# A change to a kernel

A Trainium2 kernel in Tile. Each change is traced through the code before it is run; then its result is given, and at the end why.

## The inputs

From the reference program:

~~~python
D_MODEL = 1024
BATCH = 1
SEQ = 256
DEPTH = 1
PLE_DIM = 256
EPS = 1e-6
ROPE_THETA = 500000.0
RET_THETA = 10000.0
BLOCK_Q = 128
CHUNK = 128
N_BRANCH = 4
LRU_WIDTH = D_MODEL
LRU_BLOCKS = 16
LRU_BLOCK = LRU_WIDTH // LRU_BLOCKS
CONV_WIDTH = 4
LRU_C = 8.0
DIFF_HEADS = 8
DIFF_DH = D_MODEL // (2 * DIFF_HEADS)
DIFF_ROT = DIFF_DH // 4
MLA_HEADS = 8
MLA_NOPE = 128
MLA_ROPE = 64
MLA_V = 128
MLA_Q_LORA = 3 * D_MODEL // 8
MLA_KV_LORA = D_MODEL // 4
RET_HEADS = 8
RET_DK = 64
RET_DV = 128
D_FF = 4 * D_MODEL
IN_SIZES = (LRU_WIDTH, LRU_WIDTH,
            DIFF_HEADS * 2 * DIFF_DH, DIFF_HEADS * 2 * DIFF_DH, DIFF_HEADS * 2 * DIFF_DH,
            MLA_Q_LORA, MLA_KV_LORA, MLA_ROPE,
            RET_HEADS * RET_DK, RET_HEADS * RET_DK, RET_HEADS * RET_DV, RET_HEADS * RET_DV,
            N_BRANCH * D_MODEL)
IN_OFFSETS = tuple(sum(IN_SIZES[:j]) for j in range(1, len(IN_SIZES)))
N_IN = sum(IN_SIZES)
kernel_name = 'hybrid_gated_bidir_encoder'
~~~

The reference program's inputs, by name, type and shape:

~~~text
x: float32 [1, 256, 1024]
p: float32 [1, 1, 256, 256]
norm1_g: float32 [1, 1024]
w_in: float32 [1, 1024, 12992]
gate_b: float32 [1, 4, 1024]
conv_w: float32 [1, 4, 1024]
conv_b: float32 [1, 1024]
lru_wa: float32 [1, 2, 16, 64, 64]
lru_ba: float32 [1, 2, 1024]
lru_wx: float32 [1, 2, 16, 64, 64]
lru_bx: float32 [1, 2, 1024]
lru_lambda: float32 [1, 2, 1024]
diff_q_g: float32 [1, 64]
diff_k_g: float32 [1, 64]
diff_lam: float32 [1, 4, 64]
diff_sub_g: float32 [1, 128]
mla_qa_g: float32 [1, 384]
mla_wuq: float32 [1, 384, 1536]
mla_kva_g: float32 [1, 256]
mla_wukv: float32 [1, 256, 2048]
mla_q_g: float32 [1, 192]
mla_k_g: float32 [1, 192]
ret_gn_g: float32 [1, 128]
w_br_a: float32 [1, 1024, 1024]
w_br_b: float32 [1, 1024, 1024]
w_br_c: float32 [1, 1024, 1024]
w_br_d: float32 [1, 1024, 1024]
w_out: float32 [1, 1024, 1024]
norm2_g: float32 [1, 1024]
w_ff1: float32 [1, 1024, 4096]
w_ff2: float32 [1, 4096, 1024]
norm3_g: float32 [1, 1024]
w_ple_gate: float32 [1, 1024, 1024]
w_ple_proj: float32 [1, 256, 1024]
~~~

## The kernel

This version passes the check below.

~~~python
from contextlib import ExitStack
import concourse.bass as bass
import concourse.tile as tile
from concourse import mybir
from concourse.masks import make_identity
from concourse._compat import with_exitstack
F32 = mybir.dt.float32
F32R = mybir.dt.float32r
AF = mybir.ActivationFunctionType
ALU = mybir.AluOpType
AX = mybir.AxisListType
P = 128
S = 256
D = 1024
EPS = 1e-6
LAM_INIT = 0.8 - 0.6
N4, N2, NR = 13, 9, 5
O_AX, O_AG, O_BQ, O_BK, O_BV = 0, 1024, 2048, 3072, 4096
O_CQ, O_CKV, O_DQ, O_DK, O_DV, O_DG, O_G = 5120, 5504, 5824, 6336, 6848, 7872, 8896
def _plan():
    plan = []
    def A(name, k_rows, n0, nn, r0=0):
        for k0 in range(0, k_rows, 512):
            plan.append((name, r0 + k0, min(512, k_rows - k0), n0, nn, 'a'))
    def B(name, n0, nn):
        for c in range(n0, n0 + nn, 256):
            plan.append((name, 0, 1024, c, 256, 'b'))
    B('w_in', O_AX, 2048)
    for n0, nn in ((O_BQ, 3072), (O_DQ, 3072)):
        for c in range(n0, n0 + nn, 512):
            A('w_in', 1024, c, 512)
    A('w_in', 1024, O_CQ, 384)
    A('w_in', 1024, O_CKV, 320)
    for hp in range(4):
        A('mla_wuq', 384, 384 * hp, 384)
        A('mla_wukv', 256, 512 * hp, 512)
    B('w_in', O_G, 4096)
    for n in 'abcd':
        B('w_br_' + n, 0, 1024)
    for name, k_rows in (('w_out', 1024), ('w_ff2', 4096), ('w_ple_gate', 1024), ('w_ple_proj', 256)):
        for c in (0, 512):
            A(name, k_rows, c, 512)
    B('w_ff1', 0, 4096)
    return plan
def _offsets():
    offs, n = {}, 0
    for e in _plan():
        offs[e[:1] + e[1:2] + e[3:4]] = (n, e)
        n += e[2] * e[4]
    return offs, n
def _pack_weights(w):
    import numpy as np
    offs, n = _offsets()
    flat = np.empty(n, np.float32)
    for o, (name, r0, rows, n0, nn, mode) in offs.values():
        v = w[name][0][r0:r0 + rows, n0:n0 + nn].reshape(rows // P, P, nn)
        if mode == 'a':
            v = v.transpose(1, 0, 2)
        else:
            v = v.reshape(rows // P, P, nn // P, P).transpose(1, 2, 0, 3)
        flat[o:o + rows * nn] = v.reshape(-1)
    return flat
_COLS = (('norm1_g', 8), ('conv_w', 32), ('conv_b', 8), ('lru_ba', 16), ('lru_bx', 16), ('lru_lambda', 16),
         ('mla_qa_g', 3), ('mla_kva_g', 2), ('norm2_g', 8), ('norm3_g', 8), ('gate_b', 32), ('diff_sub_g', 1),
         ('ret_gn_g', 1), ('mla_q_g', 1), ('mla_k_g', 1), ('diff_q_g', 1), ('diff_k_g', 1))
_COL = {}
for _n, _k in _COLS:
    _COL[_n] = sum(_COL_k for _COL_n, _COL_k in _COLS[:len(_COL)])
N_COL = sum(k for _, k in _COLS)
O_GR, O_LAM, O_ROPE = N_COL, N_COL + 320, N_COL + 576
N_PAR = N_COL + 576 + 576
def _pack_params(w):
    import numpy as np
    out = np.empty((P, N_PAR), np.float32)
    for name, k in _COLS:
        v = np.asarray(w[name][0])
        if name in ('diff_q_g', 'diff_k_g'):
            v = np.concatenate([np.ones(16, np.float32), v[16:]] * 2)
        elif name in ('mla_q_g', 'mla_k_g'):
            v = v[:P]
        out[:, _COL[name]:_COL[name] + k] = v.reshape(k, P).T
    rows = []
    for dn, mn in (('diff_q_g', 'mla_q_g'), ('diff_k_g', 'mla_k_g')):
        d, m = np.asarray(w[dn][0])[:16], np.asarray(w[mn][0])[P:]
        rows += [d, m, d[8:], d[:8], m[32:], m[:32]]
    rows.append(np.asarray(w['diff_lam'][0]).reshape(-1))
    out[:, O_GR:O_ROPE] = np.concatenate(rows)[None, :]
    out[:, O_ROPE:] = _rope().reshape(2, P, 288).transpose(1, 0, 2).reshape(P, 576)
    return out
def _pack_lru(w):
    import numpy as np
    out = np.zeros((2, 2, P, 2, 4, P), np.float32)
    for y, name in enumerate(('lru_wa', 'lru_wx')):
        v = np.asarray(w[name][0]).reshape(2, 2, 4, 2, 64, 64)
        for e in range(2):
            out[:, :, 64 * e:64 * e + 64, y, :, 64 * e:64 * e + 64] = v[:, :, :, e].transpose(1, 0, 3, 2, 4)
    return out
def _rope():
    import numpy as np
    def tab(rot, theta):
        inv = np.float32(theta) ** (-np.arange(0, rot, 2, dtype=np.float32) / np.float32(rot))
        ang = np.arange(S, dtype=np.float32)[:, None] * inv.astype(np.float32)[None, :]
        c, s = np.cos(ang).astype(np.float32), np.sin(ang).astype(np.float32)
        return [c, c, -s, s]
    return np.concatenate(tab(16, 500000.0) + tab(64, 500000.0) + tab(64, 10000.0), axis=1).astype(np.float32)
def _decay():
    import numpy as np
    lg = np.log1p(-np.exp2(-5.0 - np.arange(8, dtype=np.float64)))
    i = np.arange(S, dtype=np.float64)
    dist = np.abs(i[:, None] - i[None, :]).reshape(2, P, S).transpose(1, 0, 2)
    return np.ascontiguousarray(np.exp(lg[None, :, None, None] * dist[:, None]).astype(np.float32))
def _pack(w):
    import numpy as np
    return {'x': np.asarray(w['x']), 'weights': _pack_weights(w), 'params': _pack_params(w), 'lru': _pack_lru(w),
            'pT': np.ascontiguousarray(np.asarray(w['p'])[0, 0].T.reshape(2, P, S).transpose(1, 0, 2)),
            'decay': _decay()}
@with_exitstack
def encoder_kernel(ctx: ExitStack, tc: tile.TileContext, a, out, dbg=None):
    nc = tc.nc
    MULT, ADD, SUB, MAX = ALU.mult, ALU.add, ALU.subtract, ALU.max
    const = ctx.enter_context(tc.tile_pool(name="const", bufs=1))
    ring = ctx.enter_context(tc.tile_pool(name="ring", bufs=4))
    psacc = ctx.enter_context(tc.tile_pool(name="psacc", bufs=4, space=bass.MemoryType.PSUM))
    psmm = ctx.enter_context(tc.tile_pool(name="psmm", bufs=4, space=bass.MemoryType.PSUM))
    small = ctx.enter_context(tc.tile_pool(name="small", bufs=4))
    def acc_bank():
        return psacc.tile([P, 512], F32, tag="acc", name="acc")
    def mm_bank():
        return psmm.tile([P, 512], F32, tag="mm", name="mm")
    def tt(o, x, y, op):
        nc.vector.tensor_tensor(out=o, in0=x, in1=y, op=op)
    def stt(o, x, s, y, op0, op1):
        nc.vector.scalar_tensor_tensor(out=o, in0=x, scalar=s, in1=y, op0=op0, op1=op1)
    def act(o, x, f, **kw):
        nc.scalar.activation(o, x, f, **kw)
    def mm(o, lhsT, rhs, start, stop):
        nc.tensor.matmul(o, lhsT=lhsT, rhs=rhs, start=start, stop=stop)
    def transpose(o, x):
        nc.tensor.transpose(o, x, ident[:x.shape[0], :x.shape[0]])
    def split(hi, lo, src):
        act(hi, src, AF.Copy)
        tt(lo, src, hi.bitcast(F32), SUB)
    def split_scaled(hi, lo, src, col):
        act(hi, src, AF.Copy, scale=col)
        stt(lo, src, col, hi.bitcast(F32), MULT, SUB)
    xs = const.tile([P, 2, D], F32, name="xs")
    for t in range(2):
        nc.sync.dma_start(xs[:, t, :], a['x'][0, t * P:(t + 1) * P, :])
    ident = const.tile([P, P], F32, name="ident")
    make_identity(nc, ident)
    eps = const.tile([P, 4], F32, name="eps")
    for j, v in enumerate((EPS, 64 * EPS, 192 * EPS, 1e-33)):
        nc.vector.memset(eps[:, j:j + 1], v)
    par = const.tile([P, N_PAR], F32, name="par")
    nc.sync.dma_start(par, a['params'])
    def c1(name, j=0):
        return par[:, _COL[name] + j:_COL[name] + j + 1]
    gr = par[:, O_GR:O_LAM].rearrange("p (j c w) -> p j c w", j=2, c=2)
    rope = par[:, O_ROPE:].rearrange("p (t w) -> p t w", t=2)
    lv = par[:, O_LAM:O_ROPE].rearrange("p (a b c) -> p a b c", a=2, b=2)
    rg = const.tile([P, 2, 2, 2, 80], F32, name="rg")
    for j in range(2):
        for cs in range(2):
            for o, w, r0 in ((0, 16, 16 * cs), (16, 64, 32 + 64 * cs)):
                g = gr[:, j, cs, o:o + w].unsqueeze(1).to_broadcast([P, 2, w])
                tt(rg[:, j, cs, :, o:o + w], rope[:, :, r0:r0 + w], g, MULT)
    lamp = const.tile([P, 2, 64], F32, name="lamp")
    tt(lamp, lv[:, :, 0, :], lv[:, :, 1, :], MULT)
    lams = const.tile([P, 4], F32, name="lams")
    nc.vector.tensor_reduce(out=lams[:, 0:2], in_=lamp, axis=AX.X, op=ADD)
    act(lams[:, 0:2], lams[:, 0:2], AF.Exp)
    stt(lams[:, 2:3], lams[:, 1:2], -LAM_INIT, lams[:, 0:1], ADD, SUB)
    neglam = lams[:, 2:3]
    subg = const.tile([P, 1], F32, name="subg")
    nc.vector.tensor_scalar(out=subg, in0=c1('diff_sub_g'), scalar1=1.0 - LAM_INIT, scalar2=None, op0=MULT)
    lamc = par[:, _COL['lru_lambda']:_COL['lru_lambda'] + 16]
    sp = const.tile([P, 2, 16], F32, name="sp")
    spt = const.tile([P, 4, 16], F32, name="spt")
    y_, s_, z_, q_ = (spt[:, j, :] for j in range(4))
    act(y_, lamc, AF.Abs)
    act(y_, y_, AF.Exp, scale=-1.0)
    nc.vector.tensor_scalar(out=s_, in0=y_, scalar1=2.0, scalar2=None, op0=ADD)
    nc.vector.reciprocal(s_, s_)
    tt(s_, s_, y_, MULT)
    tt(z_, s_, s_, MULT)
    nc.vector.tensor_scalar(out=q_, in0=z_, scalar1=1.0 / 19, scalar2=None, op0=MULT)
    for n in (17, 15, 13, 11, 9, 7, 5, 3):
        stt(q_, q_, 1.0 / n, z_, ADD, MULT)
    stt(q_, q_, 1.0, s_, ADD, MULT)
    nc.vector.tensor_scalar(out=y_, in0=lamc, scalar1=-1.0, scalar2=0.0, op0=MULT, op1=MAX)
    stt(y_, q_, 2.0, y_, MULT, ADD)
    nc.vector.tensor_scalar(out=sp[:, 0, :], in0=y_, scalar1=8.0, scalar2=None, op0=MULT)
    nc.vector.tensor_scalar(out=sp[:, 1, :], in0=y_, scalar1=-8.0, scalar2=None, op0=MULT)
    nhalf = const.tile([P, 16], F32, name="nhalf")
    nc.vector.memset(nhalf, -0.5)
    def rsqrt(v, scale, bias, e):
        nc.gpsimd.tensor_scalar(out=v, in0=v, scalar1=scale, scalar2=bias, op0=MULT, op1=ADD)
        nc.gpsimd.tensor_tensor(out=v, in0=v, in1=e, op=ALU.pow)
    def e2(n):
        return nhalf[:, :2 * n].rearrange("p (t n) -> p t n", t=2)
    xTh = const.tile([P, 8, S], F32R, name="xTh")
    xTl = const.tile([P, 8, S], F32R, name="xTl")
    def norm_to_T(src, gname, t, scratch):
        st = small.tile([P, 2], F32, tag="nst", name="nst")
        xn = scratch()
        act(xn, src, AF.Square, accum_out=st[:, 0:1])
        act(st[:, 1:2], st[:, 0:1], AF.Sqrt, scale=1.0 / D, bias=eps[:, 0:1])
        nc.vector.reciprocal(st[:, 1:2], st[:, 1:2])
        nc.vector.tensor_scalar(out=xn, in0=src, scalar1=st[:, 1:2], scalar2=None, op0=MULT)
        for k4 in range(2):
            ps = mm_bank()
            for k in range(4):
                transpose(ps[:, k * P:(k + 1) * P], xn[:, (4 * k4 + k) * P:(4 * k4 + k + 1) * P])
            for k in range(4):
                kk = 4 * k4 + k
                split_scaled(xTh[:, kk, t * P:(t + 1) * P], xTl[:, kk, t * P:(t + 1) * P],
                             ps[:, k * P:(k + 1) * P], c1(gname, kk))
    offs, _ = _offsets()
    def load(name, r0, n0):
        o, (_, _, rows, _, nn, mode) = offs[name, r0, n0]
        sz = rows * nn // P
        raw = ring.tile([P, 2048], F32, tag="raw", name="raw", bufs=3)
        nc.sync.dma_start(raw[:, :sz], a['weights'][o:o + rows * nn].rearrange("(p c) -> p c", c=sz))
        return raw
    def pieces(raw, o, n):
        hi = ring.tile([P, 1024], F32R, tag="hi", name="hi", bufs=NR)
        lo = ring.tile([P, 1024], F32R, tag="lo", name="lo", bufs=NR)
        split(hi[:, :n], lo[:, :n], raw[:, o:o + n])
        return hi, lo
    def a_mode(xh, xl, name, KT, n0, nn, toks=(0, 1)):
        ps = [acc_bank()[:, :nn] for _ in toks]
        for k0 in range(0, KT, 4):
            kc = min(4, KT - k0)
            with tc.high_priority():
                raw = load(name, k0 * P, n0)
            for p0 in range(0, kc, 2):
                kp = min(2, kc - p0)
                with tc.high_priority():
                    hi, lo = pieces(raw, p0 * nn, kp * nn)
                for o, t in zip(ps, toks):
                    ck = slice(t * P, (t + 1) * P)
                    for j in range(kp):
                        k = k0 + p0 + j
                        w = slice(j * nn, (j + 1) * nn)
                        mm(o, xh(k)[:, ck], hi[:, w], k == 0, False)
                        mm(o, xh(k)[:, ck], lo[:, w], False, False)
                        mm(o, xl(k)[:, ck], hi[:, w], False, k == KT - 1)
        return ps
    def b_mode(xh, xl, name, n0):
        ps = acc_bank().rearrange("p (f s) -> p f s", s=S)
        with tc.high_priority():
            raw = load(name, 0, n0)
        for f in range(2):
            with tc.high_priority():
                hi, lo = pieces(raw, f * 1024, 1024)
            for k in range(8):
                w = slice(k * P, (k + 1) * P)
                mm(ps[:, f, :], hi[:, w], xh(k), k == 0, False)
                mm(ps[:, f, :], hi[:, w], xl(k), False, False)
                mm(ps[:, f, :], lo[:, w], xh(k), False, k == 7)
        return ps
    W_in = 'w_in'
    xh = lambda k: xTh[:, k, :]
    xl = lambda k: xTl[:, k, :]
    with tc.tile_pool(name="br", bufs=1) as br:
        def tmp4(name, dt=F32):
            return br.tile([P, 1024], dt, tag="tmp4", name=name, bufs=N4)
        def tmp2(name, dt=F32):
            return br.tile([P, 512], dt, tag="tmp2", name=name, bufs=N2)
        for t in range(2):
            norm_to_T(xs[:, t, :], 'norm1_g', t, lambda: tmp4("xn"))
        merged = br.tile([P, 8, S], F32, name="merged")
        def yhl():
            yh = br.tile([P, 8, S], F32R, tag="yh", name="yh", bufs=1)
            yl = br.tile([P, 8, S], F32R, tag="yl", name="yl", bufs=1)
            return yh, yl
        def merge(i, yh, yl, wname):
            for f2 in range(4):
                g = br.tile([P, 2, S], F32, tag="gate", name="gate", bufs=2)
                ps = b_mode(xh, xl, W_in, O_G + i * D + f2 * 256)
                for f in range(2):
                    act(g[:, f, :], ps[:, f, :], AF.Sigmoid, bias=c1('gate_b', i * 8 + f2 * 2 + f))
                ps = b_mode(lambda k: yh[:, k, :], lambda k: yl[:, k, :], wname, f2 * 256)
                m = merged[:, 2 * f2:2 * f2 + 2, :]
                if i == 0:
                    tt(m, ps, g, MULT)
                else:
                    tt(g, ps, g, MULT)
                    tt(m, m, g, ADD)
        def a_in(f4):
            xc = tmp4("xc").rearrange("p (f s) -> p f s", s=S)
            for f2 in range(2):
                ps = b_mode(xh, xl, W_in, O_AX + f4 * 512 + f2 * 256)
                for f in range(2):
                    i = 2 * f2 + f
                    j = 4 * f4 + i
                    act(xc[:, i, :], ps[:, f, :], AF.Identity, scale=c1('conv_w', 16 + j), bias=c1('conv_b', j))
                    for w, o0, i0, n in ((0, 2, 0, 254), (1, 1, 0, 255), (3, 0, 1, 255)):
                        stt(xc[:, i, o0:o0 + n], ps[:, f, i0:i0 + n], c1('conv_w', 8 * w + j),
                            xc[:, i, o0:o0 + n], MULT, ADD)
            bds = []
            for d in range(2):
                b = tmp4("bd")
                nc.sync.dma_start(b, a['lru'][f4, d].rearrange("p y f n -> p (y f n)"))
                b = b.rearrange("p (y f n) -> p y f n", y=2, n=P)
                bds.append(b)
            return xc, bds
        def a_mix(f4, xc, bds, yh, yl):
            h0 = None
            for d in range(2):
                rr = tmp4("rr").rearrange("p (f s) -> p f s", s=S)
                ii = tmp4("ii").rearrange("p (f s) -> p f s", s=S)
                aa = tmp4("aa").rearrange("p (f s) -> p f s", s=S)
                for f2 in range(2):
                    for y, (dst, bn) in enumerate(((rr, 'lru_ba'), (ii, 'lru_bx'))):
                        ps = mm_bank().rearrange("p (f s) -> p f s", s=S)
                        for f in range(2):
                            mm(ps[:, f, :], bds[d][:, y, 2 * f2 + f, :], xc[:, 2 * f2 + f, :], True, True)
                        for f in range(2):
                            act(dst[:, 2 * f2 + f, :], ps[:, f, :], AF.Sigmoid,
                                bias=c1(bn, 8 * d + 4 * f4 + 2 * f2 + f))
                for j in range(4):
                    c = 8 * d + 4 * f4 + j
                    act(aa[:, j, :], rr[:, j, :], AF.Exp, scale=sp[:, 1, c:c + 1])
                    act(rr[:, j, :], rr[:, j, :], AF.Tanh, scale=sp[:, 0, c:c + 1])
                for f2 in range(2):
                    v = slice(2 * f2, 2 * f2 + 2)
                    sq = tmp2("sq").rearrange("p (f s) -> p f s", s=S)
                    act(sq, aa[:, v, :], AF.Square)
                    stt(rr[:, v, :], sq, 1.0, rr[:, v, :], ADD, MULT)
                tt(ii, ii, xc, MULT)
                act(rr, rr, AF.Sqrt, bias=eps[:, 3:4])
                tt(ii, ii, rr, MULT)
                first = 0 if d == 0 else S - 1
                nc.vector.memset(aa[:, :, first:first + 1], 0.0)
                ao, uo, ho = (x.rearrange("p f s -> p (f s)") for x in (aa, ii, rr))
                if d == 1:
                    ao, uo, ho = ao[:, ::-1], uo[:, ::-1], ho[:, ::-1]
                nc.vector.tensor_tensor_scan(out=ho, data0=ao, data1=uo, initial=0.0, op0=MULT, op1=ADD)
                if d == 0:
                    h0 = rr
            tt(rr, rr, h0, ADD)
            for f2 in range(2):
                ps = b_mode(xh, xl, W_in, O_AG + f4 * 512 + f2 * 256)
                gel = tmp2("gel").rearrange("p (f s) -> p f s", s=S)
                act(gel, ps, AF.Gelu_apprx_tanh)
                v = slice(2 * f2, 2 * f2 + 2)
                w = slice(4 * f4 + 2 * f2, 4 * f4 + 2 * f2 + 2)
                tt(gel, rr[:, v, :], gel, MULT)
                split(yh[:, w, :], yl[:, w, :], gel)
        def rope_rows(dst, src, C, Sn, half, shape):
            ta = tmp2("ropea")
            tb = tmp2("ropeb")
            n = 1
            for s in shape:
                n *= s
            if len(shape) == 3:
                ta, tb = (x[:, :n].rearrange("p (a b c) -> p a b c", a=shape[0], b=shape[1]) for x in (ta, tb))
            else:
                ta, tb = (x[:, :n].rearrange("p (a b) -> p a b", a=shape[0]) for x in (ta, tb))
            tt(ta, src, C, MULT)
            tt(tb[..., 0:half], src[..., half:2 * half], Sn[..., 0:half], MULT)
            tt(tb[..., half:2 * half], src[..., 0:half], Sn[..., half:2 * half], MULT)
            tt(dst, ta, tb, ADD)
        def pair_T(src):
            pt = mm_bank().rearrange("p (h s) -> p h s", s=S)
            for h in range(2):
                for t in range(2):
                    transpose(pt[:, h, t * P:(t + 1) * P], src(t, h))
            return pt
        def y_to_T(y, c, yh, yl, gcol):
            for h2 in range(2):
                pt = pair_T(lambda t, h: y[:, t, 2 * h2 + h, :])
                w = slice(4 * c + 2 * h2, 4 * c + 2 * h2 + 2)
                split_scaled(yh[:, w, :], yl[:, w, :], pt, gcol)
        def b_in(c):
            qT = tmp4("bqT").rearrange("p (h s) -> p h s", s=S)
            kT = tmp4("bkT").rearrange("p (h s) -> p h s", s=S)
            v = tmp4("bv").rearrange("p (t h e) -> p t h e", t=2, e=P)
            rq = None
            for j, (o0, dst) in enumerate(((O_BQ, qT), (O_BK, kT))):
                ps = a_mode(xh, xl, W_in, 8, o0 + 512 * c, 512)
                ss = small.tile([P, 2, 8], F32, tag=f"brs{j}", name="brs", bufs=2)
                xr = tmp4("bx").rearrange("p (t g e) -> p t g e", t=2, e=64)
                for t in range(2):
                    sq = tmp2("bsq")
                    act(sq, ps[t], AF.Square)
                    nc.vector.tensor_reduce(out=ss[:, t, :], in_=sq.rearrange("p (g e) -> p g e", e=64),
                                            axis=AX.X, op=ADD)
                    if j == 0:
                        act(xr[:, t], ps[t].rearrange("p (g e) -> p g e", e=64), AF.Copy)
                if j == 0:
                    rq = ss
                    rsqrt(ss, 1.0, 64 * EPS, e2(8))
                else:
                    rsqrt(ss, 1.0 / 64, EPS, e2(8))
                if j == 1:
                    for t in range(2):
                        tt(xr[:, t], ps[t].rearrange("p (g e) -> p g e", e=64),
                           ss[:, t, :].unsqueeze(2).to_broadcast([P, 8, 64]), MULT)
                xv = xr[:, :, :, 0:16]
                C = rg[:, j, 0, :, 0:16].unsqueeze(2).to_broadcast([P, 2, 8, 16])
                Sn = rg[:, j, 1, :, 0:16].unsqueeze(2).to_broadcast([P, 2, 8, 16])
                rope_rows(xv, xv, C, Sn, 8, (2, 8, 16))
                for h2 in range(2):
                    pt = pair_T(lambda t, h: xr[:, t, 4 * h2 + 2 * h:4 * h2 + 2 * h + 2, :]
                                .rearrange("p g e -> p (g e)"))
                    act(dst[:, 2 * h2:2 * h2 + 2, :], pt, AF.Copy, scale=c1(('diff_q_g', 'diff_k_g')[j]))
            ps = a_mode(xh, xl, W_in, 8, O_BV + 512 * c, 512)
            for t in range(2):
                act(v[:, t], ps[t].rearrange("p (h e) -> p h e", e=P), AF.Copy)
            return qT, kT, v, rq
        def b_mix(c, qT, kT, v, rq, yh, yl):
            y = tmp4("by").rearrange("p (t h e) -> p t h e", t=2, e=P)
            ss = small.tile([P, 2, 4], F32, tag="bss", name="bss", bufs=2)
            r1 = small.tile([P, 2, 4], F32, tag="br1", name="br1", bufs=2)
            for h in range(4):
                e = tmp4("be").rearrange("p (m t s) -> p m t s", t=2, m=2)
                sm = small.tile([P, 2, 2, 2], F32, tag="bsm", name="bsm")
                pm = [mm_bank().rearrange("p (t s) -> p t s", s=S) for _ in range(2)]
                for t in range(2):
                    for m in range(2):
                        w = slice(64 * m, 64 * m + 64)
                        mm(pm[m][:, t, :], qT[w, h, t * P:(t + 1) * P], kT[w, h, :], True, True)
                for m in range(2):
                    nc.vector.tensor_reduce(out=sm[:, 0, m, :], in_=pm[m], axis=AX.X, op=MAX, negate=True)
                    tt(sm[:, 0, m, :], sm[:, 0, m, :], rq[:, :, 2 * h + m], MULT)
                    for t in range(2):
                        act(e[:, m, t, :], pm[m][:, t, :], AF.Exp, scale=rq[:, t, 2 * h + m:2 * h + m + 1],
                            bias=sm[:, 0, m, t:t + 1], accum_out=sm[:, 1, m, t:t + 1])
                rs = small.tile([P, 2, 2], F32, tag="brs", name="brs")
                nc.vector.reciprocal(rs, sm[:, 1])
                nc.vector.tensor_copy(r1[:, :, h], rs[:, 0, :])
                stt(rs[:, 1, :], rs[:, 1, :], neglam, sm[:, 1, 0, :], MULT, MULT)
                for t in range(2):
                    stt(e[:, 0, t, :], e[:, 1, t, :], rs[:, 1, t:t + 1], e[:, 0, t, :], MULT, ADD)
                pt = pair_T(lambda t, k: e[:, 0, t, k * P:(k + 1) * P])
                aT = tmp2("baT").rearrange("p (k s) -> p k s", s=S)
                act(aT, pt, AF.Copy)
                po = mm_bank()[:, 0:256].rearrange("p (t e) -> p t e", e=P)
                for t in range(2):
                    for k in range(2):
                        mm(po[:, t, :], aT[:, k, t * P:(t + 1) * P], v[:, k, h, :], k == 0, k == 1)
                act(y[:, :, h, :], po, AF.Copy)
                sq = tmp2("bosq")[:, 0:256].rearrange("p (t e) -> p t e", e=P)
                act(sq, po, AF.Square)
                nc.vector.tensor_reduce(out=ss[:, :, h], in_=sq, axis=AX.X, op=ADD)
            tt(ss, ss, r1, MULT)
            tt(ss, ss, r1, MULT)
            rsqrt(ss, 1.0 / P, EPS, e2(4))
            tt(ss, ss, r1, MULT)
            tt(y, y, ss.unsqueeze(3).to_broadcast([P, 2, 4, P]), MULT)
            y_to_T(y, c, yh, yl, subg)
        def c_in():
            cs = [tmp4("cs") for _ in range(2)]
            sc = small.tile([P, 2, 4], F32, tag="csc", name="csc", bufs=1)
            for c0, n0, w, nn, j in ((0, O_CQ, 384, 384, 0), (384, O_CKV, 256, 320, 1)):
                ps = a_mode(xh, xl, W_in, 8, n0, nn)
                for t in range(2):
                    sq = tmp2("csq")
                    act(sq[:, :w], ps[t][:, :w], AF.Square, accum_out=sc[:, t, j:j + 1])
                    if j == 1:
                        act(sq[:, w:nn], ps[t][:, w:nn], AF.Square, accum_out=sc[:, t, 2:3])
                        act(cs[t][:, 640:704], ps[t][:, w:nn], AF.Copy)
                rsqrt(sc[:, :, j:j + 1], 1.0 / w, EPS, e2(1))
                for t in range(2):
                    nc.vector.tensor_scalar(out=cs[t][:, c0:c0 + w], in0=ps[t][:, :w], scalar1=sc[:, t, j:j + 1],
                                            scalar2=None, op0=MULT)
            cTh = br.tile([P, 5, S], F32R, name="cTh")
            cTl = br.tile([P, 5, S], F32R, name="cTl")
            for k in range(5):
                pt = mm_bank()[:, :S]
                for t in range(2):
                    transpose(pt[:, t * P:(t + 1) * P], cs[t][:, k * P:(k + 1) * P])
                g = c1('mla_qa_g', k) if k < 3 else c1('mla_kva_g', k - 3)
                split_scaled(cTh[:, k, :], cTl[:, k, :], pt, g)
            kpr = small.tile([P, 2, 64], F32, tag="kpr", name="kpr", bufs=1)
            for t in range(2):
                x = cs[t][:, 640:704]
                C, Sn = rg[:, 1, 0, t, 16:80], rg[:, 1, 1, t, 16:80]
                ta = tmp2("kpa")
                tt(ta[:, 0:64], x, C, MULT)
                tt(ta[:, 64:96], x[:, 32:64], Sn[:, 0:32], MULT)
                tt(ta[:, 96:128], x[:, 0:32], Sn[:, 32:64], MULT)
                tt(kpr[:, t, :], ta[:, 0:64], ta[:, 64:128], ADD)
            return cTh, cTl, sc, kpr
        def c_proj(hp, cTh, cTl, sc, kpr):
            qn = tmp2("cqn").rearrange("p (h s) -> p h s", s=S)
            kn = tmp2("ckn").rearrange("p (h s) -> p h s", s=S)
            pe = tmp2("cpe").rearrange("p (j s) -> p j s", s=S)
            v = tmp2("cv").rearrange("p (t h e) -> p t h e", t=2, e=P)
            rq = small.tile([P, 2, 2], F32, tag="crq", name="crq", bufs=4)
            rk = small.tile([P, 2, 2], F32, tag="crk", name="crk", bufs=2)
            ps = a_mode(lambda k: cTh[:, k, :], lambda k: cTl[:, k, :], 'mla_wuq', 3, 384 * hp, 384)
            qs = tmp4("cqs")[:, :768].rearrange("p (t h e) -> p t h e", t=2, h=2)
            for t in range(2):
                pv = ps[t].rearrange("p (h e) -> p h e", h=2)
                act(qs[:, t], pv, AF.Copy)
                sq = tmp2("cqsq")[:, :384].rearrange("p (h e) -> p h e", h=2)
                act(sq, pv, AF.Square)
                nc.vector.tensor_reduce(out=rq[:, t, :], in_=sq, axis=AX.X, op=ADD)
            rsqrt(rq, 1.0, 192 * EPS, e2(2))
            pp = tmp2("cpp").rearrange("p (j t h e) -> p j t h e", j=2, t=2, h=2)
            C = rg[:, 0, 0, :, 16:80].unsqueeze(2).to_broadcast([P, 2, 2, 64])
            Sn = rg[:, 0, 1, :, 16:80].unsqueeze(2).to_broadcast([P, 2, 2, 64])
            rope_rows(pp[:, 0], qs[:, :, :, 128:192], C, Sn, 32, (2, 2, 64))
            act(qn, pair_T(lambda t, h: qs[:, t, h, 0:128]), AF.Copy, scale=c1('mla_q_g'))
            ps = a_mode(lambda k: cTh[:, 3 + k, :], lambda k: cTl[:, 3 + k, :], 'mla_wukv', 2, 512 * hp, 512)
            pv = [x.rearrange("p (h c e) -> p h c e", h=2, c=2) for x in ps]
            for t in range(2):
                act(v[:, t], pv[t][:, :, 1, :], AF.Copy)
                sq = tmp2("cksq")[:, :256].rearrange("p (h e) -> p h e", h=2)
                act(sq, pv[t][:, :, 0, :], AF.Square)
                nc.vector.tensor_reduce(out=rk[:, t, :], in_=sq, axis=AX.X, op=ADD)
            tt(rk, rk, sc[:, :, 2:3].to_broadcast([P, 2, 2]), ADD)
            rsqrt(rk, 1.0 / 192, EPS, e2(2))
            ks = tmp2("cks").rearrange("p (t h e) -> p t h e", t=2, h=2)
            for t in range(2):
                tt(ks[:, t], pv[t][:, :, 0, :], rk[:, t, :].unsqueeze(2).to_broadcast([P, 2, P]), MULT)
                tt(pp[:, 1, t], kpr[:, t].unsqueeze(1).to_broadcast([P, 2, 64]),
                   rk[:, t, :].unsqueeze(2).to_broadcast([P, 2, 64]), MULT)
            act(kn, pair_T(lambda t, h: ks[:, t, h, :]), AF.Copy, scale=c1('mla_k_g'))
            act(pe, pair_T(lambda t, j: pp[:, j, t].rearrange("p h e -> p (h e)")), AF.Copy)
            return qn, kn, pe, v, rq
        def c_mix(hp, qn, kn, pe, v, rq, yh, yl):
            po = mm_bank().rearrange("p (h s) -> p h s", s=S)
            for h in range(2):
                w = slice(64 * h, 64 * h + 64)
                e = tmp2("ce").rearrange("p (t s) -> p t s", s=S)
                sm = small.tile([P, 2, 2], F32, tag="csm", name="csm")
                ps = mm_bank().rearrange("p (t s) -> p t s", s=S)
                for t in range(2):
                    ck = slice(t * P, (t + 1) * P)
                    mm(ps[:, t, :], qn[:, h, ck], kn[:, h, :], True, False)
                    mm(ps[:, t, :], pe[w, 0, ck], pe[w, 1, :], False, True)
                nc.vector.tensor_reduce(out=sm[:, :, 0], in_=ps, axis=AX.X, op=MAX, negate=True)
                tt(sm[:, :, 0], sm[:, :, 0], rq[:, :, h], MULT)
                for t in range(2):
                    act(e[:, t, :], ps[:, t, :], AF.Exp, scale=rq[:, t, h:h + 1], bias=sm[:, t, 0:1],
                        accum_out=sm[:, t, 1:2])
                nc.vector.reciprocal(sm[:, :, 1], sm[:, :, 1])
                for t in range(2):
                    nc.vector.tensor_scalar(out=e[:, t, :], in0=e[:, t, :], scalar1=sm[:, t, 1:2], scalar2=None,
                                            op0=MULT)
                eT = tmp2("ceT").rearrange("p (k s) -> p k s", s=S)
                act(eT, pair_T(lambda t, k: e[:, t, k * P:(k + 1) * P]), AF.Copy)
                for k in range(2):
                    mm(po[:, h, :], v[:, k, h, :], eT[:, k, :], k == 0, k == 1)
            split(yh[:, 2 * hp:2 * hp + 2, :], yl[:, 2 * hp:2 * hp + 2, :], po)
        def d_in():
            qk = []
            for j, o0 in enumerate((O_DQ, O_DK)):
                ps = a_mode(xh, xl, W_in, 8, o0, 512)
                xr = tmp4("dx").rearrange("p (t h e) -> p t h e", t=2, e=64)
                for t in range(2):
                    C = rope[:, t, 160:224].unsqueeze(1).to_broadcast([P, 8, 64])
                    Sn = rope[:, t, 224:288].unsqueeze(1).to_broadcast([P, 8, 64])
                    rope_rows(xr[:, t], ps[t].rearrange("p (h e) -> p h e", e=64), C, Sn, 32, (8, 64))
                dst = tmp4("dqk").rearrange("p (h s) -> p h s", s=S)
                for h4 in range(2):
                    pt = pair_T(lambda t, h: xr[:, t, 4 * h4 + 2 * h:4 * h4 + 2 * h + 2, :]
                                .rearrange("p g e -> p (g e)"))
                    act(dst[:, 2 * h4:2 * h4 + 2, :], pt, AF.Copy, scale=1.0 if j == 0 else 0.125)
                qk.append(dst)
            return qk
        def d_vg(c):
            v = tmp4("dv").rearrange("p (t h e) -> p t h e", t=2, e=P)
            sg = tmp4("dsg").rearrange("p (t h e) -> p t h e", t=2, e=P)
            dec = []
            for j in range(2):
                d = tmp4("dec").rearrange("p (h k s) -> p h k s", h=2, s=S)
                nc.sync.dma_start(d, a['decay'][:, 4 * c + 2 * j:4 * c + 2 * j + 2])
                dec.append(d)
            ps = a_mode(xh, xl, W_in, 8, O_DV + 512 * c, 512)
            for t in range(2):
                act(v[:, t], ps[t].rearrange("p (h e) -> p h e", e=P), AF.Copy)
            ps = a_mode(xh, xl, W_in, 8, O_DG + 512 * c, 512)
            for t in range(2):
                pv = ps[t].rearrange("p (h e) -> p h e", e=P)
                act(sg[:, t], pv, AF.Sigmoid)
                tt(sg[:, t], sg[:, t], pv, MULT)
            return v, sg, dec
        def d_mix(c, q, k_, v, sg, dec, yh, yl):
            y = tmp4("dy").rearrange("p (t h e) -> p t h e", t=2, e=P)
            mv = small.tile([P, 2, 4, 2], F32, tag="dmv", name="dmv", bufs=2)
            for h in range(4):
                w = slice(64 * (h % 2), 64 * (h % 2) + 64)
                g = 2 * c + h // 2
                ps = mm_bank().rearrange("p (k s) -> p k s", s=S)
                for k in range(2):
                    mm(ps[:, k, :], k_[w, g, k * P:(k + 1) * P], q[w, g, :], True, True)
                st = tmp2("dst").rearrange("p (k s) -> p k s", s=S)
                tt(st, ps, dec[h // 2][:, h % 2], MULT)
                po = mm_bank()[:, 0:256].rearrange("p (t e) -> p t e", e=P)
                for t in range(2):
                    for k in range(2):
                        mm(po[:, t, :], st[:, k, t * P:(t + 1) * P], v[:, k, h, :], k == 0, k == 1)
                act(y[:, :, h, :], po, AF.Copy)
                bn = small.tile([P, 2, 6], F32, tag="dbn", name="dbn")
                for t in range(2):
                    nc.vector.bn_stats(bn[:, t, :], y[:, t, h, :])
                    nc.vector.bn_aggr(mv[:, t, h, :], bn[:, t, :])
            rsqrt(mv[:, :, :, 1], 1.0, EPS, e2(4))
            for t in range(2):
                for h in range(4):
                    nc.vector.tensor_scalar(out=y[:, t, h, :], in0=y[:, t, h, :], scalar1=mv[:, t, h, 0:1],
                                            scalar2=mv[:, t, h, 1:2], op0=SUB, op1=MULT)
            tt(y, y, sg, MULT)
            y_to_T(y, c, yh, yl, c1('ret_gn_g'))
        def dump(n, yh, yl):
            if dbg is not None:
                dbg(nc, n, yh, yl)
        ai = [a_in(0), a_in(1)]
        yy = yhl()
        bi = [b_in(0)]
        a_mix(0, *ai[0], *yy)
        bi.append(b_in(1))
        a_mix(1, *ai[1], *yy)
        dump('a', *yy)
        merge(0, *yy, 'w_br_a')
        yy = yhl()
        ci = c_in()
        b_mix(0, *bi[0], *yy)
        cp = [c_proj(0, *ci)]
        b_mix(1, *bi[1], *yy)
        dump('b', *yy)
        merge(1, *yy, 'w_br_b')
        yy = yhl()
        for hp in range(1, 4):
            cp.append(c_proj(hp, *ci))
            c_mix(hp - 1, *cp[hp - 1], *yy)
        q, k_ = d_in()
        c_mix(3, *cp[3], *yy)
        dump('c', *yy)
        merge(2, *yy, 'w_br_c')
        yy = yhl()
        vg = [d_vg(0)]
        vg.append(d_vg(1))
        d_mix(0, q, k_, *vg[0], *yy)
        d_mix(1, q, k_, *vg[1], *yy)
        dump('d', *yy)
        merge(3, *yy, 'w_br_d')
        mTh, mTl = yhl()
        for f2 in range(4):
            w = slice(2 * f2, 2 * f2 + 2)
            split(mTh[:, w, :], mTl[:, w, :], merged[:, w, :])
        dump('m', mTh, mTl)
        for c in range(2):
            ps = a_mode(lambda k: mTh[:, k, :], lambda k: mTl[:, k, :], 'w_out', 8, 512 * c, 512)
            for t in range(2):
                o = xs[:, t, 512 * c:512 * c + 512]
                tt(o, ps[t], o, ADD)
    with tc.tile_pool(name="ff", bufs=1) as ff:
        pt = ff.tile([P, 2, S], F32, name="pt")
        nc.sync.dma_start(pt, a['pT'])
        pTh = ff.tile([P, 2, S], F32R, name="pTh")
        pTl = ff.tile([P, 2, S], F32R, name="pTl")
        split(pTh, pTl, pt)
        proj = ff.tile([P, 2, D], F32, name="proj")
        for c in range(2):
            ps = a_mode(lambda k: pTh[:, k, :], lambda k: pTl[:, k, :], 'w_ple_proj', 2, 512 * c, 512)
            for t in range(2):
                act(proj[:, t, 512 * c:512 * c + 512], ps[t], AF.Copy)
        for t in range(2):
            norm_to_T(xs[:, t, :], 'norm2_g', t, lambda: ff.tile([P, D], F32, tag="xn", name="xn", bufs=2))
        hTh = ff.tile([P, 32, S], F32R, name="hTh")
        hTl = ff.tile([P, 32, S], F32R, name="hTl")
        for f2 in range(16):
            ps = b_mode(xh, xl, 'w_ff1', f2 * 256)
            rl = ff.tile([P, 2, S], F32, tag="rl", name="rl", bufs=3)
            act(rl, ps, AF.Relu)
            tt(rl, rl, rl, MULT)
            split(hTh[:, 2 * f2:2 * f2 + 2, :], hTl[:, 2 * f2:2 * f2 + 2, :], rl)
        for c in range(2):
            ps = a_mode(lambda k: hTh[:, k, :], lambda k: hTl[:, k, :], 'w_ff2', 32, 512 * c, 512)
            for t in range(2):
                o = xs[:, t, 512 * c:512 * c + 512]
                tt(o, ps[t], o, ADD)
        for t in range(2):
            norm_to_T(xs[:, t, :], 'norm3_g', t, lambda: ff.tile([P, D], F32, tag="xn", name="xn", bufs=2))
        for c in range(2):
            ps = a_mode(xh, xl, 'w_ple_gate', 8, 512 * c, 512)
            for t in range(2):
                g = ff.tile([P, 512], F32, tag="pg", name="pg", bufs=4)
                cc = slice(512 * c, 512 * c + 512)
                act(g, ps[t], AF.Sigmoid)
                tt(g, g, proj[:, t, cc], MULT)
                tt(g, g, xs[:, t, cc], ADD)
                nc.sync.dma_start(out[0, t * P:(t + 1) * P, cc], g)
def kernel(**inputs):
    import numpy as _np
    import concourse.bacc as _bacc
    import concourse.tile as _tile
    from concourse import mybir as _mybir
    from concourse.bass_utils import run_bass_kernel_spmd as _run
    nc = _bacc.Bacc("TRN2", target_bir_lowering=False, num_devices=1)
    arrays, args = {}, {}
    for name, v in _pack({n: _np.asarray(v) for n, v in inputs.items()}).items():
        arrays[f"in_{name}_dram"] = v
        args[name] = nc.dram_tensor(f"in_{name}_dram", v.shape, _mybir.dt.from_np(v.dtype), kind="ExternalInput").ap()
    out = nc.dram_tensor("out_0_dram", (1, S, D), F32, kind="ExternalOutput").ap()
    with _tile.TileContext(nc) as tc:
        encoder_kernel(tc, args, out)
    r = _run(nc, [arrays], core_ids=[0])
    return r.results[0]["out_0_dram"]
~~~

## The check

Each version is built for the chip and then run in the instruction-level simulator with its race detector on. The run must end, and the outputs must be finite and agree with the reference within bounds. A version can fail by a data race, a semaphore race, a deadlock, NaN or inf, wrong values, a read of memory that it has not written, or a refusal by the build. The simulator fills memory that was never written with NaN and refuses most reads of bytes that still belong to an earlier tile. Tile gives a tile its slot at its first write; tiles of one tag take their slots in the order in which the code first writes them, while other ready work may be reordered; a deadlock over slots is found when the kernel is built.

## Change 1, to the kernel above

~~~diff
--- before.py
+++ after.py
@@ -14,7 +14,7 @@
 D = 1024
 EPS = 1e-6
 LAM_INIT = 0.8 - 0.6
-N4, N2, NR = 13, 9, 5
+N4, N2, NR, NY, NG = 12, 10, 5, 8, 4
 O_AX, O_AG, O_BQ, O_BK, O_BV = 0, 1024, 2048, 3072, 4096
 O_CQ, O_CKV, O_DQ, O_DK, O_DV, O_DG, O_G = 5120, 5504, 5824, 6336, 6848, 7872, 8896
 def _plan():
@@ -115,7 +115,7 @@
             'pT': np.ascontiguousarray(np.asarray(w['p'])[0, 0].T.reshape(2, P, S).transpose(1, 0, 2)),
             'decay': _decay()}
 @with_exitstack
-def encoder_kernel(ctx: ExitStack, tc: tile.TileContext, a, out, dbg=None):
+def encoder_kernel(ctx: ExitStack, tc: tile.TileContext, a, out):
     nc = tc.nc
     MULT, ADD, SUB, MAX = ALU.mult, ALU.add, ALU.subtract, ALU.max
     const = ctx.enter_context(tc.tile_pool(name="const", bufs=1))
@@ -143,9 +143,12 @@
     def split_scaled(hi, lo, src, col):
         act(hi, src, AF.Copy, scale=col)
         stt(lo, src, col, hi.bitcast(F32), MULT, SUB)
-    xs = const.tile([P, 2, D], F32, name="xs")
-    for t in range(2):
-        nc.sync.dma_start(xs[:, t, :], a['x'][0, t * P:(t + 1) * P, :])
+    keep = const.tile([P, 2048], F32, name="keep")
+    merged = keep.rearrange("p (k s) -> p k s", s=S)
+    xs = keep.rearrange("p (t d) -> p t d", t=2)
+    def load_x(t, pool_tile):
+        nc.sync.dma_start(pool_tile, a['x'][0, t * P:(t + 1) * P, :])
+        return pool_tile
     ident = const.tile([P, P], F32, name="ident")
     make_identity(nc, ident)
     eps = const.tile([P, 4], F32, name="eps")
@@ -267,20 +270,28 @@
             return br.tile([P, 1024], dt, tag="tmp4", name=name, bufs=N4)
         def tmp2(name, dt=F32):
             return br.tile([P, 512], dt, tag="tmp2", name=name, bufs=N2)
+        with tc.high_priority():
+            x0 = [load_x(t, tmp4("x0")) for t in range(2)]
         for t in range(2):
-            norm_to_T(xs[:, t, :], 'norm1_g', t, lambda: tmp4("xn"))
-        merged = br.tile([P, 8, S], F32, name="merged")
+            norm_to_T(x0[t], 'norm1_g', t, lambda: tmp4("xn"))
         def yhl():
-            yh = br.tile([P, 8, S], F32R, tag="yh", name="yh", bufs=1)
-            yl = br.tile([P, 8, S], F32R, tag="yl", name="yl", bufs=1)
-            return yh, yl
-        def merge(i, yh, yl, wname):
+            return [[br.tile([P, 4, S], F32R, tag="y4", name="y4", bufs=NY) for _ in range(2)] for _ in range(2)]
+        def yk(y, i):
+            return lambda k: y[k // 4][i][:, k % 4, :]
+        def yw(y, k, n=2):
+            return y[k // 4][0][:, k % 4:k % 4 + n, :], y[k // 4][1][:, k % 4:k % 4 + n, :]
+        def gates(i):
+            gs = []
             for f2 in range(4):
-                g = br.tile([P, 2, S], F32, tag="gate", name="gate", bufs=2)
+                g = br.tile([P, 2, S], F32, tag="gate", name="gate", bufs=NG)
                 ps = b_mode(xh, xl, W_in, O_G + i * D + f2 * 256)
                 for f in range(2):
                     act(g[:, f, :], ps[:, f, :], AF.Sigmoid, bias=c1('gate_b', i * 8 + f2 * 2 + f))
-                ps = b_mode(lambda k: yh[:, k, :], lambda k: yl[:, k, :], wname, f2 * 256)
+                gs.append(g)
+            return gs
+        def merge(i, gs, y, wname):
+            for f2, g in enumerate(gs):
+                ps = b_mode(yk(y, 0), yk(y, 1), wname, f2 * 256)
                 m = merged[:, 2 * f2:2 * f2 + 2, :]
                 if i == 0:
                     tt(m, ps, g, MULT)
@@ -305,7 +316,7 @@
                 b = b.rearrange("p (y f n) -> p y f n", y=2, n=P)
                 bds.append(b)
             return xc, bds
-        def a_mix(f4, xc, bds, yh, yl):
+        def a_mix(f4, xc, bds):
             h0 = None
             for d in range(2):
                 rr = tmp4("rr").rearrange("p (f s) -> p f s", s=S)
@@ -340,14 +351,15 @@
                 if d == 0:
                     h0 = rr
             tt(rr, rr, h0, ADD)
+            return rr
+        def a_out(f4, rr, yy):
             for f2 in range(2):
                 ps = b_mode(xh, xl, W_in, O_AG + f4 * 512 + f2 * 256)
                 gel = tmp2("gel").rearrange("p (f s) -> p f s", s=S)
                 act(gel, ps, AF.Gelu_apprx_tanh)
                 v = slice(2 * f2, 2 * f2 + 2)
-                w = slice(4 * f4 + 2 * f2, 4 * f4 + 2 * f2 + 2)
                 tt(gel, rr[:, v, :], gel, MULT)
-                split(yh[:, w, :], yl[:, w, :], gel)
+                split(*yw(yy, 4 * f4 + 2 * f2), gel)
         def rope_rows(dst, src, C, Sn, half, shape):
             ta = tmp2("ropea")
             tb = tmp2("ropeb")
@@ -368,11 +380,10 @@
                 for t in range(2):
                     transpose(pt[:, h, t * P:(t + 1) * P], src(t, h))
             return pt
-        def y_to_T(y, c, yh, yl, gcol):
+        def y_to_T(y, c, yy, gcol):
             for h2 in range(2):
                 pt = pair_T(lambda t, h: y[:, t, 2 * h2 + h, :])
-                w = slice(4 * c + 2 * h2, 4 * c + 2 * h2 + 2)
-                split_scaled(yh[:, w, :], yl[:, w, :], pt, gcol)
+                split_scaled(*yw(yy, 4 * c + 2 * h2), pt, gcol)
         def b_in(c):
             qT = tmp4("bqT").rearrange("p (h s) -> p h s", s=S)
             kT = tmp4("bkT").rearrange("p (h s) -> p h s", s=S)
@@ -410,7 +421,7 @@
             for t in range(2):
                 act(v[:, t], ps[t].rearrange("p (h e) -> p h e", e=P), AF.Copy)
             return qT, kT, v, rq
-        def b_mix(c, qT, kT, v, rq, yh, yl):
+        def b_mix(c, qT, kT, v, rq, yy):
             y = tmp4("by").rearrange("p (t h e) -> p t h e", t=2, e=P)
             ss = small.tile([P, 2, 4], F32, tag="bss", name="bss", bufs=2)
             r1 = small.tile([P, 2, 4], F32, tag="br1", name="br1", bufs=2)
@@ -450,7 +461,7 @@
             rsqrt(ss, 1.0 / P, EPS, e2(4))
             tt(ss, ss, r1, MULT)
             tt(y, y, ss.unsqueeze(3).to_broadcast([P, 2, 4, P]), MULT)
-            y_to_T(y, c, yh, yl, subg)
+            y_to_T(y, c, yy, subg)
         def c_in():
             cs = [tmp4("cs") for _ in range(2)]
             sc = small.tile([P, 2, 4], F32, tag="csc", name="csc", bufs=1)
@@ -466,14 +477,15 @@
                 for t in range(2):
                     nc.vector.tensor_scalar(out=cs[t][:, c0:c0 + w], in0=ps[t][:, :w], scalar1=sc[:, t, j:j + 1],
                                             scalar2=None, op0=MULT)
-            cTh = br.tile([P, 5, S], F32R, name="cTh")
-            cTl = br.tile([P, 5, S], F32R, name="cTl")
+            cq = [tmp4("cqT", F32R).rearrange("p (k s) -> p k s", s=S) for _ in range(2)]
+            ckv = [tmp2("ckvT", F32R).rearrange("p (k s) -> p k s", s=S) for _ in range(2)]
             for k in range(5):
                 pt = mm_bank()[:, :S]
                 for t in range(2):
                     transpose(pt[:, t * P:(t + 1) * P], cs[t][:, k * P:(k + 1) * P])
                 g = c1('mla_qa_g', k) if k < 3 else c1('mla_kva_g', k - 3)
-                split_scaled(cTh[:, k, :], cTl[:, k, :], pt, g)
+                hl = [x[:, k, :] for x in cq] if k < 3 else [x[:, k - 3, :] for x in ckv]
+                split_scaled(*hl, pt, g)
             kpr = small.tile([P, 2, 64], F32, tag="kpr", name="kpr", bufs=1)
             for t in range(2):
                 x = cs[t][:, 640:704]
@@ -483,15 +495,15 @@
                 tt(ta[:, 64:96], x[:, 32:64], Sn[:, 0:32], MULT)
                 tt(ta[:, 96:128], x[:, 0:32], Sn[:, 32:64], MULT)
                 tt(kpr[:, t, :], ta[:, 0:64], ta[:, 64:128], ADD)
-            return cTh, cTl, sc, kpr
-        def c_proj(hp, cTh, cTl, sc, kpr):
+            return cq, ckv, sc, kpr
+        def c_proj(hp, cq, ckv, sc, kpr):
             qn = tmp2("cqn").rearrange("p (h s) -> p h s", s=S)
             kn = tmp2("ckn").rearrange("p (h s) -> p h s", s=S)
             pe = tmp2("cpe").rearrange("p (j s) -> p j s", s=S)
             v = tmp2("cv").rearrange("p (t h e) -> p t h e", t=2, e=P)
             rq = small.tile([P, 2, 2], F32, tag="crq", name="crq", bufs=4)
             rk = small.tile([P, 2, 2], F32, tag="crk", name="crk", bufs=2)
-            ps = a_mode(lambda k: cTh[:, k, :], lambda k: cTl[:, k, :], 'mla_wuq', 3, 384 * hp, 384)
+            ps = a_mode(lambda k: cq[0][:, k, :], lambda k: cq[1][:, k, :], 'mla_wuq', 3, 384 * hp, 384)
             qs = tmp4("cqs")[:, :768].rearrange("p (t h e) -> p t h e", t=2, h=2)
             for t in range(2):
                 pv = ps[t].rearrange("p (h e) -> p h e", h=2)
@@ -505,7 +517,7 @@
             Sn = rg[:, 0, 1, :, 16:80].unsqueeze(2).to_broadcast([P, 2, 2, 64])
             rope_rows(pp[:, 0], qs[:, :, :, 128:192], C, Sn, 32, (2, 2, 64))
             act(qn, pair_T(lambda t, h: qs[:, t, h, 0:128]), AF.Copy, scale=c1('mla_q_g'))
-            ps = a_mode(lambda k: cTh[:, 3 + k, :], lambda k: cTl[:, 3 + k, :], 'mla_wukv', 2, 512 * hp, 512)
+            ps = a_mode(lambda k: ckv[0][:, k, :], lambda k: ckv[1][:, k, :], 'mla_wukv', 2, 512 * hp, 512)
             pv = [x.rearrange("p (h c e) -> p h c e", h=2, c=2) for x in ps]
             for t in range(2):
                 act(v[:, t], pv[t][:, :, 1, :], AF.Copy)
@@ -522,7 +534,7 @@
             act(kn, pair_T(lambda t, h: ks[:, t, h, :]), AF.Copy, scale=c1('mla_k_g'))
             act(pe, pair_T(lambda t, j: pp[:, j, t].rearrange("p h e -> p (h e)")), AF.Copy)
             return qn, kn, pe, v, rq
-        def c_mix(hp, qn, kn, pe, v, rq, yh, yl):
+        def c_mix(hp, qn, kn, pe, v, rq, yy):
             po = mm_bank().rearrange("p (h s) -> p h s", s=S)
             for h in range(2):
                 w = slice(64 * h, 64 * h + 64)
@@ -546,7 +558,7 @@
                 act(eT, pair_T(lambda t, k: e[:, t, k * P:(k + 1) * P]), AF.Copy)
                 for k in range(2):
                     mm(po[:, h, :], v[:, k, h, :], eT[:, k, :], k == 0, k == 1)
-            split(yh[:, 2 * hp:2 * hp + 2, :], yl[:, 2 * hp:2 * hp + 2, :], po)
+            split(*yw(yy, 2 * hp), po)
         def d_in():
             qk = []
             for j, o0 in enumerate((O_DQ, O_DK)):
@@ -580,7 +592,7 @@
                 act(sg[:, t], pv, AF.Sigmoid)
                 tt(sg[:, t], sg[:, t], pv, MULT)
             return v, sg, dec
-        def d_mix(c, q, k_, v, sg, dec, yh, yl):
+        def d_mix(c, q, k_, v, sg, dec, yy):
             y = tmp4("dy").rearrange("p (t h e) -> p t h e", t=2, e=P)
             mv = small.tile([P, 2, 4, 2], F32, tag="dmv", name="dmv", bufs=2)
             for h in range(4):
@@ -606,50 +618,41 @@
                     nc.vector.tensor_scalar(out=y[:, t, h, :], in0=y[:, t, h, :], scalar1=mv[:, t, h, 0:1],
                                             scalar2=mv[:, t, h, 1:2], op0=SUB, op1=MULT)
             tt(y, y, sg, MULT)
-            y_to_T(y, c, yh, yl, c1('ret_gn_g'))
-        def dump(n, yh, yl):
-            if dbg is not None:
-                dbg(nc, n, yh, yl)
+            y_to_T(y, c, yy, c1('ret_gn_g'))
         ai = [a_in(0), a_in(1)]
-        yy = yhl()
+        ya = yhl()
         bi = [b_in(0)]
-        a_mix(0, *ai[0], *yy)
+        ha = [a_mix(0, *ai[0])]
+        yb = yhl()
         bi.append(b_in(1))
-        a_mix(1, *ai[1], *yy)
-        dump('a', *yy)
-        merge(0, *yy, 'w_br_a')
-        yy = yhl()
+        ha.append(a_mix(1, *ai[1]))
+        b_mix(0, *bi[0], yb)
+        for f4 in range(2):
+            a_out(f4, ha[f4], ya)
         ci = c_in()
-        b_mix(0, *bi[0], *yy)
-        cp = [c_proj(0, *ci)]
-        b_mix(1, *bi[1], *yy)
-        dump('b', *yy)
-        merge(1, *yy, 'w_br_b')
-        yy = yhl()
-        for hp in range(1, 4):
-            cp.append(c_proj(hp, *ci))
-            c_mix(hp - 1, *cp[hp - 1], *yy)
+        b_mix(1, *bi[1], yb)
+        merge(0, gates(0), ya, 'w_br_a')
+        yc = yhl()
+        cp = [c_proj(hp, *ci) for hp in range(4)]
+        for hp in range(4):
+            c_mix(hp, *cp[hp], yc)
         q, k_ = d_in()
-        c_mix(3, *cp[3], *yy)
-        dump('c', *yy)
-        merge(2, *yy, 'w_br_c')
-        yy = yhl()
-        vg = [d_vg(0)]
-        vg.append(d_vg(1))
-        d_mix(0, q, k_, *vg[0], *yy)
-        d_mix(1, q, k_, *vg[1], *yy)
-        dump('d', *yy)
-        merge(3, *yy, 'w_br_d')
-        mTh, mTl = yhl()
+        merge(1, gates(1), yb, 'w_br_b')
+        yd = yhl()
+        for c in range(2):
+            vg = d_vg(c)
+            d_mix(c, q, k_, *vg, yd)
+        merge(2, gates(2), yc, 'w_br_c')
+        merge(3, gates(3), yd, 'w_br_d')
+        ym = yhl()
         for f2 in range(4):
-            w = slice(2 * f2, 2 * f2 + 2)
-            split(mTh[:, w, :], mTl[:, w, :], merged[:, w, :])
-        dump('m', mTh, mTl)
+            split(*yw(ym, 2 * f2), merged[:, 2 * f2:2 * f2 + 2, :])
+        x0 = [load_x(t, tmp4("x0")) for t in range(2)]
         for c in range(2):
-            ps = a_mode(lambda k: mTh[:, k, :], lambda k: mTl[:, k, :], 'w_out', 8, 512 * c, 512)
-            for t in range(2):
-                o = xs[:, t, 512 * c:512 * c + 512]
-                tt(o, ps[t], o, ADD)
+            ps = a_mode(yk(ym, 0), yk(ym, 1), 'w_out', 8, 512 * c, 512)
+            for t in range(2):
+                w = slice(512 * c, 512 * c + 512)
+                tt(xs[:, t, w], ps[t], x0[t][:, w], ADD)
     with tc.tile_pool(name="ff", bufs=1) as ff:
         pt = ff.tile([P, 2, S], F32, name="pt")
         nc.sync.dma_start(pt, a['pT'])
~~~

### Trace

Step 1. The hunks in order.
- Constants: tag `tmp4` goes from 13 to 12 slots, `tmp2` from 9 to 10. `NY=8` and `NG=4` are new.
- `dbg` and `dump` go.
- `xs` becomes a view of `keep` [P, 2048]; `merged` is a second view of it. `load_x` loads x into a given tile.
- x arrives in `tmp4` tiles `x0`. `yhl` returns 2x2 tiles [P,4,S] of tag `y4`, with accessors `yk` and `yw`. `gates` is split from `merge`, tag `gate` with 4 slots.
- `a_mix` returns `rr`; `a_out` does the gelu and the split.
- `y_to_T`, `b_mix`, `c_mix`, `d_mix` take `yy`.
- `c_in`: `cTh`/`cTl` become `cq` (two `tmp4`) and `ckv` (two `tmp2`).
- The driver order is rewritten; all four `c_proj` calls precede all `c_mix` calls. x is loaded again before `w_out`.

Step 2. Does SBUF still fit? Bytes per partition in `br`: `tmp4` -4096, `tmp2` +2048, `merged` -8192, y tiles from 16384 to 32768 (+16384), gates from 4096 to 8192 (+4096), `cTh`/`cTl` -10240. The sum is 0. In `const`, `keep` takes 8192 where `xs` took 8192. The total is unchanged, so space closes.

Step 3. Does the alias of `merged` and `xs` lose data? The first write of `xs` is `tt(xs[:, t, w], ps[t], x0[t][:, w], ADD)`. Its `ps` needs all eight k-chunks of `ym`, and each chunk comes from `split(*yw(ym, 2 * f2), merged[...])`. Every read of `merged` is therefore upstream of that write by data, and both views belong to one tile, `keep`. `merged` itself is first written by `tt(m, ps, g, MULT)` at `i == 0`, before any read.

Step 4. Index check of the new accessors. `yk`: k=0 gives tile 0 row 0, k=3 tile 0 row 3, k=7 tile 1 row 3. `yw(y, 2)` gives rows 2:4 of tile 0; `yw(y, 6)` rows 2:4 of tile 1. No pair crosses a tile. `cq` is 1024 = 4x256 wide with k 0..2 used; `ckv` is 512 = 2x256 with k-3 = 0..1 used. All are written in `c_in` before `c_proj` reads them.

Step 5. `y4` slots, in order of first write: `yb[0]`, `ya[0]`, `ya[1]`, `yb[1]` make 8 tiles. `merge(0, ...)` then releases the four of `ya`, and `yc` takes 4. `merge(1, ...)` releases `yb` and `yd` takes 4. `ym` follows merges 2 and 3. The peak is 8 against `NY=8`. Gates peak at 4 and each set is consumed before the next.

Step 6. `tmp4` with 12 slots: does `a_mix(1)` overflow? Live before it: `xc`, two `bd`, q/k/v of `bi[0]`, `ha[0]`, q/k/v of `bi[1]`, which is 10. `rr` and `ii` make 12. `aa` is a thirteenth only if `bds[0]` is still live, but `aa` is first written by `act(aa[:, j, :], rr[:, j, :], AF.Exp, ...)`, after the d=0 matmuls, the last readers of `bds[0]`. So 11 + 1 = 12. For d=1: `ii`, `aa` and `bds[0]` are gone and `h0` stays, giving 10; `rr` and `ii` make 12, `bds[1]` is released, `aa` makes 12. Tight, but enough. Afterwards the count falls: 8 at `b_mix(0)`, plus `be` and `by`.

Step 7. `tmp2` with 10 slots across `cp = [c_proj(hp, *ci) for hp in range(4)]`. Each call returns `qn, kn, pe, v`, all `tmp2`, read only by `c_mix(hp)`. `ckv` holds two more until the last `c_proj`.
- hp=0 ends with `ckv` x2 + 4 = 6 live.
- hp=1: `cqsq` tiles pass through; `ropea`, `ropeb`, `cpp` bring 9; the ropes release, leaving 7; `cqn` 8; `cv` 9; `cksq` 10, released; `cks` 10. `kn` is written from the transposes of `ks`, after which `cks` is dead: 9, then 10. `pe` follows the transposes of `pp`: 9, then 10. hp=1 ends with 2 + 8 = 10 live.
- hp=2: its first `tmp2` write is `act(sq, pv, AF.Square)` into `tmp2("cqsq")`. It is the eleventh tile.

Step 8. Can any of the ten be released without that write? `ckv` is read by the `mla_wukv` matmuls of hp=2 and hp=3, so its release waits for those. The eight others wait for `c_mix(0)` or `c_mix(1)`. Could `c_mix(0)` be scheduled early, since other ready work may be reordered? Its `qn`, `kn` and `pe` are read by matmuls into an `mm_bank()`, whose first write must follow those of the earlier `mm` tiles, including the `pair_T` banks of `c_proj(2)`. The second such bank there transposes `ks`, itself a `tmp2` tile queued behind the blocked `cqsq`. So the score banks of `c_mix(0)` cannot be first written. Its `tmp2("ce")` is also behind all of `c_proj(3)` in tag order, so `v` is not released either.

Step 9. This closes a cycle: `cqsq` of hp=2 needs a slot; the slots need `c_mix(0)` or the end of `c_proj(3)`; both need `cqsq` of hp=2. In the old order `c_proj(hp)` was followed by `c_mix(hp - 1)`, and `ckv` did not sit in this tag, so two sets at most were held. The extra slot in `N2` does not cover four sets (16 + 2).

Step 10. Remaining places, briefly. In the d branch, `tmp4` holds `dqk` x2, `dv`, `dsg`, `dec` x2 and `dy` per c: 7, or fewer once released. The late `x0` adds two after those die. New matmul operands keep F32R on both sides, and their pieces are written as F32R by `split` or `split_scaled`. `split(*yw(...), po)` reads PSUM on ScalarE, and on VectorE with one PSUM input, within the one-PSUM-tensor limit that the Trainium skill's PSUM page gives. Nothing here fails earlier than the slot cycle.

Step 11. Weighing: spaces, indices, aliasing and the `y4`, `gate` and `tmp4` counts hold. The `tmp2` count fails at hp=2 on every schedule, because the order within the `tmp2` and `mm` tags admits no escape. The forecast is a deadlock over slots, found while the kernel is built.

Verdict before the run: it deadlocks (chance of passing: 3 in 100).

### Result

The version deadlocked.

~~~text
DeadlockException: Deadlock detected!
Tile cqsq_2758 (needed by I-2759, InstActivation from kernel.py::135) is waiting for a slot of tag 'tmp2' of pool 'br' (bufs=10); all of that tag's slots are held by ckn_2505, ckn_2613, ckvT_1799, ckvT_1800, cpe_2506, cpe_2614, cqn_2504, cqn_2612, cv_2507, cv_2615.
Tile acc_2834 (needed by I-2842, InstMatmult from kernel.py::137) is waiting for a slot of tag 'acc' (without tag= or offset=, a tile's tag is its name) of pool 'psacc' (bufs=4); all of that tag's slots are held by acc_2726, acc_2727, acc_2780, acc_2781.
Tile hi_3170 (needed by I-3172, InstActivation from kernel.py::135) is waiting for a slot of tag 'hi' (without tag= or offset=, a tile's tag is its name) of pool 'ring' (bufs=5); all of that tag's slots are held by hi_2838, hi_2854, hi_2892, hi_3136, hi_3152.
Tile raw_3326 (needed by I-3327, InstDMACopy from kernel.py::226) is waiting for a slot of tag 'raw' (without tag= or offset=, a tile's tag is its name) of pool 'ring' (bufs=3); all of that tag's slots are held by raw_3168, raw_3230, raw_3264.
If the tiles on a line above must be live at the same time, raise bufs= for their tag or give some of them another tag.
  line 705, in kernel: with _tile.TileContext(nc) as tc:
~~~

## Trying a fix

Steps 7 to 9 found it: `cqsq_2758` belongs to hp=2, and the ten `tmp2` slots hold `ckvT_1799`, `ckvT_1800` and the two projection sets numbered 2504-2507 and 2612-2615. The `acc`, `hi` and `raw` lines likely follow from that wait. Each set must be consumed before the next.

~~~diff
--- before.py
+++ after.py
@@ -634,7 +634,6 @@
         merge(0, gates(0), ya, 'w_br_a')
         yc = yhl()
-        cp = [c_proj(hp, *ci) for hp in range(4)]
         for hp in range(4):
-            c_mix(hp, *cp[hp], yc)
+            c_mix(hp, *c_proj(hp, *ci), yc)
         q, k_ = d_in()
         merge(1, gates(1), yb, 'w_br_b')
~~~

In program order, `c_proj` now ends with six live `tmp2` tiles; `ce` and `ceT` make eight, below ten. Running one projection ahead would hold ten before `ce` and still fail. `y4` peaks at eight, `tmp4` in the d branch at seven, and `c_mix` holds three `mm` banks. SBUF stays unchanged. The remaining risk is a numerical or race fault in the later, never-run part; the slot counts favour a pass. Chance of passing: 90 in 100.

The patched version passed the check.

The pass confirms that the slot cycle is gone and that the later branches meet the check; the patched version was not run on a chip. The patch cures the fault. It gives up the projections' lead over the mixes in code order. Three wordings need correction. "Must be consumed before the next" holds only while `ckv` stays in `tmp2` and the tag has ten slots. "Make eight" should be seven, since `ce` is last read before `ceT` is written. "Three `mm` banks" should be two: the score bank `ps` is last read before the transposes write theirs, so beside `po` only one of the two is live.

## Why change 1 failed

The rule, given under the check, decides the case: tiles of one tag take slots at first write in code order, so the tiles that a call leaves live for a later consumer must fit in the slots together with whatever else of the tag is live at any one time until that consumer has read them. Before the change one projection was written ahead and `ckv` lay outside `tmp2`, so two sets and one mix tile, since `ce` dies before `ceT`, came to nine, the old `N2`.

On a chip. The build stops while the instructions are being ordered, so no program exists and nothing reaches a chip.

The trace in hindsight. The forecast was right, and steps 7 to 9 decided it. Step 9's "so two sets at most were held" is right: the earlier driver calls `c_proj(0)`, then `c_proj(1)` before `c_mix(0)`, and keeps that distance to the end. Its "four sets (16 + 2)" is one too many: `ckv` is last read by the `mla_wukv` matmuls of hp=3, before that call needs slots for `cv`, `ckn` and `cpe`, so four sets and `ckv` need not be live together. The new order asks for 17, at the ropes of hp=3 (2 + 12 + 3) and again at `ce` (16 + 1). The verdict does not depend on it, since the third call stops. Step 5's order "`yb[0]`, `ya[0]`, `ya[1]`, `yb[1]`" agrees with the driver. The first build stopped before the later branches were settled; the patched version passed with them unchanged, which agrees with step 10.

To carry over. When a loop of producer calls is pulled ahead of its consumers, count for each tag the most tiles that must be live at once in code order, against its slots: those that earlier calls have left live, the long-lived ones moved into that tag and not yet read for the last time, and the temporaries of the producer or consumer then running.
